# Start-up RMS statistics of layer 0: handing the token sums from PSUM to ScalarE and VectorE

A Trainium2 kernel in raw Bass, reviewed for correctness before it was run.

## The reference

~~~python
import jax
import jax.numpy as jnp
from jax import lax
import numpy as np
D_MODEL = 1024
BATCH = 1
SEQ = 512
DEPTH = 2
DEC_BATCH = 1
DEC_SEQ = 64
PAST_LEN = 128
CHUNK = 64
ML_HEADS = 4
ML_DH = 128
ML_W = ML_HEADS * ML_DH
SG_GROUPS = 4
SG_CHUNK = 128
SG_W = 512
SG_GDIM = SG_W // SG_GROUPS
SW_HEADS = 8
SW_KV = 2
SW_REP = SW_HEADS // SW_KV
SW_DH = 64
SW_W = SW_HEADS * SW_DH
SW_KVW = SW_KV * SW_DH
WINDOW = 128
WIN_CHUNKS = WINDOW // CHUNK
BAND = (WIN_CHUNKS + 1) * CHUNK
ROPE_THETA = 10000.0
FFN_HIDDEN = 2816
N_BRANCH = 3
EPS = 1e-6
SPLIT_SIZES = (ML_W, ML_W, ML_W, ML_W, ML_HEADS, ML_HEADS, SG_W, SG_W, SW_W, SW_KVW, SW_KVW, N_BRANCH * D_MODEL)
D_IN = 4 * ML_W + 2 * ML_HEADS + 2 * SG_W + SW_W + 2 * SW_KVW + N_BRANCH * D_MODEL
kernel_name = 'hybrid_mlstm_gmlp_swa_stream_step'
def rms_norm(x, g):
    xf = x.astype(jnp.float32)
    y = xf * lax.rsqrt(jnp.mean(xf * xf, axis=-1, keepdims=True) + EPS)
    return (y * g.astype(jnp.float32)).astype(x.dtype)
def layer_norm(x, g, b):
    xf = x.astype(jnp.float32)
    mu = jnp.mean(xf, axis=-1, keepdims=True)
    var = jnp.mean(jnp.square(xf - mu), axis=-1, keepdims=True)
    y = (xf - mu) * lax.rsqrt(var + EPS)
    return (y * g.astype(jnp.float32) + b.astype(jnp.float32)).astype(x.dtype)
def rope(x, pos):
    half = x.shape[-1] // 2
    inv = ROPE_THETA ** (-jnp.arange(half, dtype=jnp.float32) / half)
    ang = pos.astype(jnp.float32)[:, None] * inv[None, :]
    cos = jnp.cos(ang)[:, None, :]
    sin = jnp.sin(ang)[:, None, :]
    xf = x.astype(jnp.float32)
    x1, x2 = xf[..., :half], xf[..., half:]
    return jnp.concatenate([x1 * cos - x2 * sin, x1 * sin + x2 * cos], axis=-1).astype(x.dtype)
def split_in(z):
    idx = np.cumsum(np.array(SPLIT_SIZES))[:-1].tolist()
    return jnp.split(z, idx, axis=-1)
def mlstm_chunk(carry, q, k, v, ig, lf):
    C, n, m = carry
    L = q.shape[2]
    b = jnp.cumsum(lf, axis=-1)
    logD = b[..., :, None] - b[..., None, :] + ig[..., None, :]
    logD = jnp.where(jnp.tril(jnp.ones((L, L), bool)), logD, -jnp.inf)
    inter = b + m[..., None]
    m_t = jnp.maximum(inter, jnp.max(logD, axis=-1))
    w_intra = jnp.exp(logD - m_t[..., None])
    w_inter = jnp.exp(inter - m_t)
    s = jnp.einsum('bhtd,bhsd->bhts', q, k) * w_intra
    num = w_inter[..., None] * jnp.einsum('bhtd,bhde->bhte', q, C) + jnp.einsum('bhts,bhse->bhte', s, v)
    den = w_inter * jnp.einsum('bhtd,bhd->bht', q, n) + jnp.sum(s, axis=-1)
    h = num / jnp.maximum(jnp.abs(den), jnp.exp(-m_t))[..., None]
    bL = b[..., -1]
    log_ws = bL[..., None] - b + ig
    m_new = jnp.maximum(bL + m, jnp.max(log_ws, axis=-1))
    decay = jnp.exp(bL + m - m_new)
    ws = jnp.exp(log_ws - m_new[..., None])
    C_new = decay[..., None, None] * C + jnp.einsum('bhs,bhsd,bhse->bhde', ws, k, v)
    n_new = decay[..., None] * n + jnp.einsum('bhs,bhsd->bhd', ws, k)
    return (C_new, n_new, m_new), h
def mlstm_scan(q, k, v, ig, lf):
    B, H, S, _ = q.shape
    nC = S // CHUNK
    def chunks(t):
        return jnp.moveaxis(t.reshape(t.shape[:2] + (nC, CHUNK) + t.shape[3:]), 2, 0)
    init = (jnp.zeros((B, H, ML_DH, ML_DH), jnp.float32),
            jnp.zeros((B, H, ML_DH), jnp.float32),
            jnp.zeros((B, H), jnp.float32))
    state, hs = lax.scan(lambda carry, xs: mlstm_chunk(carry, *xs), init,
                         (chunks(q), chunks(k), chunks(v), chunks(ig), chunks(lf)))
    h = jnp.moveaxis(hs, 0, 2).reshape(B, H, S, ML_DH)
    return h, state
def spatial_gating(u, v, ln_g, ln_b, w_s, b_s, L):
    B, S, _ = v.shape
    vn = layer_norm(v, ln_g, ln_b)
    vc = vn.reshape(B, S // L, L, SG_GROUPS, SG_GDIM)
    w = jnp.where(jnp.tril(jnp.ones((L, L), bool)), w_s[:, :L, :L], 0)
    z = jnp.einsum('gpr,bnrgc->bnpgc', w, vc) + b_s[:, :L].T[None, None, :, :, None]
    return u * z.reshape(B, S, SG_W), vn
def sink_softmax(s, sink):
    mx = jnp.maximum(jnp.max(s, axis=-1, keepdims=True), sink)
    p = jnp.exp(s - mx)
    return p / (jnp.sum(p, axis=-1, keepdims=True) + jnp.exp(sink - mx))
def swa_prompt(q, k, v, sinks):
    B, S = q.shape[:2]
    nC = S // CHUNK
    pad = WIN_CHUNKS * CHUNK
    def bands(t):
        tp = jnp.pad(t, ((0, 0), (pad, 0), (0, 0), (0, 0))).reshape(B, nC + WIN_CHUNKS, CHUNK, SW_KV, SW_DH)
        return jnp.concatenate([tp[:, j:j + nC] for j in range(WIN_CHUNKS + 1)], axis=2)
    kb, vb = bands(k), bands(v)
    qb = q.reshape(B, nC, CHUNK, SW_KV, SW_REP, SW_DH)
    s = jnp.einsum('bcqgrd,bckgd->bcgrqk', qb, kb).astype(jnp.float32) * (SW_DH ** -0.5)
    key_chunk = jnp.arange(nC)[:, None] - WIN_CHUNKS + jnp.arange(BAND)[None, :] // CHUNK
    s = jnp.where((key_chunk >= 0)[None, :, None, None, None, :], s, -jnp.inf)
    sink = sinks.astype(jnp.float32).reshape(SW_KV, SW_REP)[None, None, :, :, None, None]
    p = sink_softmax(s, sink).astype(v.dtype)
    return jnp.einsum('bcgrqk,bckgd->bcqgrd', p, vb).reshape(B, S, SW_W)
def swa_sample(q, k, v, cache_k, cache_v, sinks):
    B, T = q.shape[:2]
    kf = jnp.concatenate([cache_k.astype(k.dtype), k], axis=1)
    vf = jnp.concatenate([cache_v.astype(v.dtype), v], axis=1)
    qb = q.reshape(B, T, SW_KV, SW_REP, SW_DH)
    s = jnp.einsum('bqgrd,bkgd->bgrqk', qb, kf).astype(jnp.float32) * (SW_DH ** -0.5)
    sink = sinks.astype(jnp.float32).reshape(SW_KV, SW_REP)[None, :, :, None, None]
    p = sink_softmax(s, sink).astype(v.dtype)
    return jnp.einsum('bgrqk,bkgd->bqgrd', p, vf).reshape(B, T, SW_W)
def block(x, c, p, pos, st):
    B, S, _ = x.shape
    mod = jax.nn.silu(c) @ p['w_ada'] + p['b_ada']
    sh1, sc1, g1, sh2, sc2, g2 = [t[:, None, :] for t in jnp.split(mod, 6, axis=-1)]
    h = rms_norm(x, p['g_pre_mix']) * (1 + sc1) + sh1
    mq, mk, mv, mo, mi, mf, su, sv, wq, wk, wv, gl = split_in(h @ p['w_in'])
    def heads(t):
        return t.reshape(B, S, ML_HEADS, ML_DH).transpose(0, 2, 1, 3).astype(jnp.float32)
    q = heads(mq)
    k = heads(mk) * (ML_DH ** -0.5)
    v = heads(mv)
    ig = (mi.astype(jnp.float32) + p['b_igate'].astype(jnp.float32)).transpose(0, 2, 1)
    lf = jax.nn.log_sigmoid(mf.astype(jnp.float32) + p['b_fgate'].astype(jnp.float32)).transpose(0, 2, 1)
    if st is None:
        h_ml, (C, n, m) = mlstm_scan(q, k, v, ig, lf)
    else:
        carry = (st[0].astype(jnp.float32), st[1].astype(jnp.float32), st[2].astype(jnp.float32))
        (C, n, m), h_ml = mlstm_chunk(carry, q, k, v, ig, lf)
    h_ml = h_ml.transpose(0, 2, 1, 3).reshape(B, S, ML_W).astype(x.dtype)
    y_ml = jax.nn.sigmoid(mo) * h_ml
    L = SG_CHUNK if st is None else S
    y_sg, v_norm = spatial_gating(su, sv, p['ln_v_g'], p['ln_v_b'], p['w_spatial'], p['b_spatial'], L)
    qs = rope(wq.reshape(B, S, SW_HEADS, SW_DH), pos)
    ks = rope(wk.reshape(B, S, SW_KV, SW_DH), pos)
    vs = wv.reshape(B, S, SW_KV, SW_DH)
    if st is None:
        y_sw = swa_prompt(qs, ks, vs, p['swa_sinks'])
        new_k, new_v = ks[:, -WINDOW:], vs[:, -WINDOW:]
    else:
        y_sw = swa_sample(qs, ks, vs, st[3], st[4], p['swa_sinks'])
        new_k, new_v = ks, vs
    gates = jax.nn.sigmoid(gl).reshape(B, S, N_BRANCH, D_MODEL)
    merged = (gates[:, :, 0] * (y_ml @ p['w_br_mlstm'])
              + gates[:, :, 1] * (y_sg @ p['w_br_gmlp'])
              + gates[:, :, 2] * (y_sw @ p['w_br_swa']))
    x = x + g1 * rms_norm(merged @ p['w_out'], p['g_post_mix'])
    h2 = rms_norm(x, p['g_pre_ffn']) * (1 + sc2) + sh2
    gate, up = jnp.split(h2 @ p['w_ffn_in'], 2, axis=-1)
    f = (jax.nn.silu(gate) * up) @ p['w_ffn_out']
    x = x + g2 * rms_norm(f, p['g_post_ffn'])
    return x, (C, n, m, new_k, new_v, v_norm)
def setup_inputs(seed: int = 0) -> dict:
    key = jax.random.key(seed)
    ks = jax.random.split(key, 32)
    nrm = jax.random.normal
    f32 = jnp.float32
    wc = min(WINDOW, PAST_LEN)
    return {
        'x_prompt': nrm(ks[0], (BATCH, SEQ, D_MODEL), f32),
        'x_sample': nrm(ks[1], (DEC_BATCH, DEC_SEQ, D_MODEL), f32),
        'c_prompt': nrm(ks[2], (BATCH, D_MODEL), f32),
        'c_sample': nrm(ks[3], (DEC_BATCH, D_MODEL), f32),
        'state_mlstm_C': nrm(ks[4], (DEPTH, DEC_BATCH, ML_HEADS, ML_DH, ML_DH), f32) * ML_DH ** -0.5,
        'state_mlstm_n': nrm(ks[5], (DEPTH, DEC_BATCH, ML_HEADS, ML_DH), f32) * 0.5,
        'state_mlstm_m': jax.random.uniform(ks[6], (DEPTH, DEC_BATCH, ML_HEADS), f32, -1.0, 1.0),
        'cache_swa_k': nrm(ks[7], (DEPTH, DEC_BATCH, wc, SW_KV, SW_DH), f32),
        'cache_swa_v': nrm(ks[8], (DEPTH, DEC_BATCH, wc, SW_KV, SW_DH), f32),
        'w_ada': nrm(ks[9], (DEPTH, D_MODEL, 6 * D_MODEL), f32) * 0.5 * D_MODEL ** -0.5,
        'b_ada': nrm(ks[10], (DEPTH, 6 * D_MODEL), f32) * 0.02,
        'g_pre_mix': 1.0 + 0.02 * nrm(ks[11], (DEPTH, D_MODEL), f32),
        'g_post_mix': 1.0 + 0.02 * nrm(ks[12], (DEPTH, D_MODEL), f32),
        'g_pre_ffn': 1.0 + 0.02 * nrm(ks[13], (DEPTH, D_MODEL), f32),
        'g_post_ffn': 1.0 + 0.02 * nrm(ks[14], (DEPTH, D_MODEL), f32),
        'w_in': nrm(ks[15], (DEPTH, D_MODEL, D_IN), f32) * D_MODEL ** -0.5,
        'b_igate': 0.1 * nrm(ks[16], (DEPTH, ML_HEADS), f32),
        'b_fgate': jnp.linspace(3.0, 6.0, ML_HEADS, dtype=f32)[None, :] + 0.1 * nrm(ks[17], (DEPTH, ML_HEADS), f32),
        'ln_v_g': 1.0 + 0.02 * nrm(ks[18], (DEPTH, SG_W), f32),
        'ln_v_b': 0.02 * nrm(ks[19], (DEPTH, SG_W), f32),
        'w_spatial': nrm(ks[20], (DEPTH, SG_GROUPS, SG_CHUNK, SG_CHUNK), f32) * 0.5 * SG_CHUNK ** -0.5,
        'b_spatial': 1.0 + 0.02 * nrm(ks[21], (DEPTH, SG_GROUPS, SG_CHUNK), f32),
        'swa_sinks': 0.5 * nrm(ks[22], (DEPTH, SW_HEADS), f32),
        'w_br_mlstm': nrm(ks[23], (DEPTH, ML_W, D_MODEL), f32) * ML_W ** -0.5,
        'w_br_gmlp': nrm(ks[24], (DEPTH, SG_W, D_MODEL), f32) * SG_W ** -0.5,
        'w_br_swa': nrm(ks[25], (DEPTH, SW_W, D_MODEL), f32) * SW_W ** -0.5,
        'w_out': nrm(ks[26], (DEPTH, D_MODEL, D_MODEL), f32) * D_MODEL ** -0.5,
        'w_ffn_in': nrm(ks[27], (DEPTH, D_MODEL, 2 * FFN_HIDDEN), f32) * D_MODEL ** -0.5,
        'w_ffn_out': nrm(ks[28], (DEPTH, FFN_HIDDEN, D_MODEL), f32) * FFN_HIDDEN ** -0.5,
    }
def reference(x_prompt, x_sample, c_prompt, c_sample, state_mlstm_C, state_mlstm_n, state_mlstm_m,
              cache_swa_k, cache_swa_v, w_ada, b_ada, g_pre_mix, g_post_mix, g_pre_ffn, g_post_ffn,
              w_in, b_igate, b_fgate, ln_v_g, ln_v_b, w_spatial, b_spatial, swa_sinks,
              w_br_mlstm, w_br_gmlp, w_br_swa, w_out, w_ffn_in, w_ffn_out):
    pos_p = jnp.arange(x_prompt.shape[1])
    pos_s = PAST_LEN + jnp.arange(x_sample.shape[1])
    xp, xs = x_prompt, x_sample
    new_p = [[] for _ in range(5)]
    new_s = [[] for _ in range(6)]
    for l in range(DEPTH):
        p = dict(w_ada=w_ada[l], b_ada=b_ada[l], g_pre_mix=g_pre_mix[l], g_post_mix=g_post_mix[l],
                 g_pre_ffn=g_pre_ffn[l], g_post_ffn=g_post_ffn[l], w_in=w_in[l], b_igate=b_igate[l],
                 b_fgate=b_fgate[l], ln_v_g=ln_v_g[l], ln_v_b=ln_v_b[l], w_spatial=w_spatial[l],
                 b_spatial=b_spatial[l], swa_sinks=swa_sinks[l], w_br_mlstm=w_br_mlstm[l],
                 w_br_gmlp=w_br_gmlp[l], w_br_swa=w_br_swa[l], w_out=w_out[l],
                 w_ffn_in=w_ffn_in[l], w_ffn_out=w_ffn_out[l])
        xp, st_p = block(xp, c_prompt, p, pos_p, None)
        xs, st_s = block(xs, c_sample, p, pos_s,
                         (state_mlstm_C[l], state_mlstm_n[l], state_mlstm_m[l], cache_swa_k[l], cache_swa_v[l]))
        for lst, a in zip(new_p, st_p[:5]):
            lst.append(a)
        for lst, a in zip(new_s, st_s):
            lst.append(a)
    C_p, n_p, m_p, k_p, v_p = [jnp.stack(a) for a in new_p]
    C_s, n_s, m_s, k_s, v_s, gv_s = [jnp.stack(a) for a in new_s]
    return (xp, xs, C_p, n_p, m_p, k_p, v_p, C_s, n_s, m_s, k_s, v_s, gv_s)
_drawn_inputs = setup_inputs
def setup_inputs(seed=0):
    import zlib
    import numpy as np
    out = dict(_drawn_inputs(seed))
    spreads = {}
    factors = {'g_post_mix': 4.629,
     'g_pre_ffn': 3.911,
     'g_post_ffn': 5.72,
     'ln_v_g': 2.907,
     'ln_v_b': 2.84,
     'b_spatial': 7.572,
     'swa_sinks': 8.0}
    for name, (base, spread) in spreads.items():
        noise = np.random.default_rng([zlib.crc32(name.encode()), seed]).standard_normal(out[name].shape)
        drawn = base * np.exp(spread * noise) if base else spread * noise
        out[name] = jnp.asarray(drawn.astype(out[name].dtype))
    for name, factor in factors.items():
        out[name] = (out[name] * factor).astype(out[name].dtype)
    return out
~~~

## The kernel before

This version failed with a data race:

~~~text
PsumBankConflict: PSUM bank conflict (core 0): Activation READ(ps) and the earlier DVE READ(ps) both use PSUM bank 0, partitions 0-31, and nothing orders them: the earlier instruction is DVE instruction #25 and engine Activation is only synchronized with DVE instructions through #24. Two engines may not access one 2048-byte PSUM bank within the same 32-partition quadrant at the same time, reads included and whether or not their bytes overlap (here partitions 0-127 on DVE and 0-127 on Activation): the bank is one single-ported RAM per partition and the hardware does not arbitrate. On trn2 the NEFF runs to completion and NRT reports TRAINIUM_NC_ERROR_TYPE_PSUM_COLLISION (NRT_EXEC_COMPLETED_WITH_ERR, code 1004), a colliding read can return corrupted data and a colliding Activation or DVE write is mostly dropped; measured for every pairing of a PE write, an Activation read or write and a DVE read or write in one block, clean across quadrants and across banks. Order the two with a semaphore wait, or put them on different banks. (neuron-cc's scheduler fences such pairs, in a pass concourse does not run; Tile serializes the accesses to each PSUM bank.)
Prior Instruction I-20269 : DVE TensorCopy wait:S[group_done]>=1 out=[dt.float32@u_cols_set:[[15, 128], [1, 5]]] in=[dt.float32@ps_set:[[4096, 128], [1, 5]]]  update:S[dve_step]++1
[cut]
~~~

Parts that the change does not touch are left out, as marked.

~~~python
import numpy as np
import concourse.bass as bass
from concourse import mybir
from contextlib import ExitStack
DEPTH, D, SEQ, DSEQ, PAST = 2, 1024, 512, 64, 128
T = SEQ + DSEQ
HALF = T // 2
KT_ = D // 128
MLH, SGG, SWH, SWD = 4, 4, 8, 64
FFN = 2816
EPS = 1e-6
NTT = SEQ // 128
C_Q, C_K, C_V, C_MO, C_IF, C_SU, C_SV, C_WQ, C_WK, C_WV, C_GL = (
    0, 512, 1024, 1536, 2048, 2056, 2568, 3080, 3592, 3720, 3848)
BLOCKS = (8, 8, 6)
SLOT = 8 * 136
NEG = -1.0e30
ML_SCALE, SW_SCALE = 128 ** -0.5, 64 ** -0.5
WOFF = {0: 0, 1: 512, 3: 896, 2: 1024, 4: 1280}
CO = {}
_at = 0
for _n, _w in (("ident", 128), ("perm", 128), ("mneg", 128), ("ones", 128), ("cos", T),
# ... lines 23 to 25 left out
NCONST = _at
# ... lines 27 to 51 left out
SWA = [(t, g) for t in range(NTT + 1) for g in range(2)]
HALVES = 12
ADA_IN = {(0, a): 0 for a in range(HALVES)}
ADA_IN.update({(1, a): 0 if a < 7 else 1 for a in range(HALVES)})
BACK_IN = {(lm, a): lm if (lm, a) == (1, 6) else i for (lm, a), i in ADA_IN.items()}
IN_P1 = {0: (1, 0), 1: (1, 10)}
BEFORE_FI = {0: {1: (1, 2), 2: (1, 4)}, 1: {}}
STREAM = {0: 3, 1: 4}
AFTER = {0: {"qk3": ((5,), (4,)), "qk4": ((6,), (5,)), "qk5": ((7,), (6,)), "qk6": ((8,), (7,)), "qk7": ((9,), (8,)),
# ... lines 61 to 66 left out
def start_order(l):
    if l == 0:
        return ["n1", "n1b", mod(0, 0), mod(0, 1), "par", mback(0, 0), mback(0, 1), mod(0, 2), mod(0, 3), "wst", "ckt",
                mback(0, 2), mback(0, 3)]
    return ["n1b"]
# ... lines 72 to 79 left out
MIX = []
# ... lines 81 to 94 left out
BRANCHES = (("ml", 0, 0), ("sw", 2, 1), ("sg", 1, 0))
# ... lines 96 to 128 left out
ORDER = [(l, n) for l in range(DEPTH)
         for n in start_order(l) + qk_order(l) + ["wvif"] + after(l, "wvif") + ["wk"] + after(l, "wk") + MIX
         + ffn_order(l)]
G = {n: i for i, n in enumerate(ORDER)}
assert len(G) == len(ORDER)
UNITS = 4
P_QK, P_WVIF, P_WK, P_V, P_MO, P_WQ, P_SU, P_SV, P_BR = 0, 8, 9, 10, 14, 18, 22, 26, 30
P_WO = P_BR + 36
P_FFN = P_WO + 8
NCH = P_FFN + sum(2 * b + 8 for b in BLOCKS)
assert NCH % 2 == 0
CHUNK_OF = {}
# ... lines 141 to 160 left out
PLAIN = {n: i for i, n in enumerate(_plain)}
RAW_LOADS = [NCH // 2 + 1, NCH // 2]
NSLOT = 5
EXTRA_SINCE = {0: {2: None, 3: None, 4: None},
# ... lines 165 to 185 left out
SLOT_OF, PRIOR = slots()
VROW_DMAS, PARAM_DMAS = 5, 10
C_STORES, O_STORES = 18, 5
def build(nc, A, O):
    f32, f32r = mybir.dt.float32, mybir.dt.float32r
    ALU, ACT, AX = mybir.AluOpType, mybir.ActivationFunctionType, mybir.AxisListType
    ds = bass.ds
    ctx = ExitStack()
    with ctx:
        def sb(name, shape, dt=f32):
            return ctx.enter_context(nc.sbuf_tensor(name, shape, dt))
        def sem(name):
            return ctx.enter_context(nc.semaphore(name))
        def overlay(name, size, *uses):
            out = {}
            for use in uses:
                with ExitStack() as s:
                    for n, shape, dt in use:
                        out[n] = s.enter_context(nc.sbuf_tensor(n, shape, dt))
            ctx.enter_context(nc.sbuf_tensor(name, [128, size], f32))
            return out
        RAW = [sb(f"raw{s}", [128, SLOT]) for s in range(2)]
        HI = [sb(f"hi{s}", [128, SLOT], f32r) for s in range(2)]
        LO = [sb(f"lo{s}", [128, SLOT], f32r) for s in range(2)]
        CST = sb("consts", [128, NCONST])
        X = sb("x_resident", [128, KT_, T])
        HP = KT_ * T + 64
# ... lines 213 to 216 left out
        MID = sb("mid", [128, KT_, T])
        TS = sb("tmp", [128, 2, T])
# ... lines 219 to 226 left out
        HX, LX = ({i: r[f"{x}x{i}"] for i in (2, 3, 4)} for x in "hl")
        YH, YL, RA, RB, COUT, XIO = (r[n] for n in ("y_hi", "y_lo", "rows_a", "rows_b", "c_out", "x_io"))
# ... lines 229 to 234 left out
        HA, LA = ({i: r[f"{x}a{i}"] for i in (3, 4)} for x in "hl")
        CKR = r["ckr"][:, :]
        VT, MO, WQ, KALL, ADA = r["v_tok"], r["mo_su"], r["wq"], r["kall"], r["ada"]
# ... lines 238 to 242 left out
        DM, W, YT, KW, SM, PT, SQ, ACC = (r[n] for n in ("dmask", "wdecay", "ytmp", "kw", "sm", "pt", "sq", "acc"))
        VSW = sb("v_swa", [128, 5, 128])
        WST = sb("w_spatial_t", [128, 4, 128])
        C0N = sb("c0_n0", [128, 4, 129])
        KOUT = sb("k_out", [128, 2, 128])
        CV = sb("cache_v", [128, 128])
        BSP = sb("b_spatial", [1, 512])
        VCOL = sb("vcol", [128, 80])
        BIF = sb("b_if", [128, 8])
        SINK = sb("sink", [128, 8])
        IFT = sb("if_tok", [128, 5, 8])
        CS = sb("c_silu", [128, 8, 32])
        CC = sb("c_cols", [128, 16])
        MODS = sb("mod", [128, DEPTH, 6, 8, 2])
        SC = sb("scales", [128, 4, 8, 2])
        AS = sb("a_cols", [128, 5, 4])
        WSC = sb("ws_cols", [128, 5, 4])
        EMC = sb("em_cols", [128, 5, 4])
        DEN = sb("den", [128, 5])
        RC = sb("rstd_cols", [128, 2, 5])
        UC = sb("u_cols", [128, 3, 5])
        EC = sb("eps_col", [128, 1])
        WIN = sb("win", [4, 64])
        DEC = sb("decay", [128, 4])
        M0 = sb("m0", [4, 1])
        NML = sb("neg_m_last", [4, 2])
        MX = sb("mx", [128, 2, 5, 4])
        SCRATCH = sb("scratch", [128, 3])
        BN = sb("bn", [128, 6])
        MV = sb("mean_var", [128, 5, 2])
        LR = sb("ln_rstd", [128, 5])
        K_ = {n: CST[:, a:b] for n, (a, b) in CO.items()}
        IDN, ONES = K_["ident"], K_["ones"]
        SEL = K_["sel"].rearrange("p (h c) -> p h c", h=4)
        QK, SU, YTK = MID, MO, KW
        KA, KB = KALL[:, 1, :], KALL[:, 0, :]
        STG, GT = KOUT, SQ
        ADA_BUF = [ADA[:, 0, :], ADA[:, 1, :], ADA2[:, :], ADA3[:, :]]
        SV = VT[:, :, :, :].rearrange("p t h c -> p (t h c)")[:, 0:2560].rearrange("p (t c) -> p t c", t=5)
        OMID = MID
        LNG, LNB = MID[:, 6, 0:512], MID[:, 7, 0:512]
        WSP, VROWS = VSW[:, 0:4, :], VSW[0:80, 4, :]
        R1, R2 = ACC[:, 0, :], ACC[:, 1, :]
        IG, BC, AR, NM = (RA[:, i, :] for i in range(4))
        EM, WR = RB[:, 0, :], RB[:, 1, :]
        LFT = TS[0:4, 0, :]
        PS = ctx.enter_context(nc.psum_tensor("ps", [128, UNITS, 1024], f32))
# ... lines 290 to 336 left out
        u_ready = event("u_ready", 2)
        root2_ready = event("root2_ready", 2)
        rstd2_ready = event("rstd2_ready", 2)
        r1_used = event("r1_used", 2)
# ... lines 341 to 356 left out
        NS = len(SWA)
# ... lines 358 to 558 left out
        def _(pe):
# ... lines 560 to 571 left out
            for l in range(DEPTH):
# ... lines 573 to 630 left out
                HM = (hmov(HH), hmov(HL))
# ... lines 632 to 640 left out
                def spread(name, j):
                    pe.wait_ge(unit_of(l, name), empty(l, name))
                    for t in range(NTT):
                        pe.matmul(unit(l, name)[:, t * 128:(t + 1) * 128],
                                  RC[:, j, t:t + 1].to_broadcast([128, 128]), IDN, start=True, stop=True)
                    pe.matmul(unit(l, name)[:, 512:576], RC[64:128, j, 4:5].to_broadcast([64, 128]), IDN[64:128, 64:128],
                              start=True, stop=True).then_inc(done_by(name), 1)
                def early_sums(p):
# ... lines 649 to 701 left out
                if l == 0:
                    pe.wait_ge(xsq_added, nth(xsq_added, l, 6))
                    pe.wait_ge(unit_of(l, "n1"), empty(l, "n1"))
                    token_sums("n1", 0, ACC[:, 2, :], True, True).then_inc(done_by("n1"), 1)
                    pe.wait_ge(rstd2_ready, nth(rstd2_ready, 0))
                    spread("n1b", 1)
# ... lines 708 to 778 left out
                def scores(h):
                    n1, n2, n3 = _a(h)
                    pe.wait_ge(unit_of(l, n1), empty(l, n1))
                    pe.wait_ge(rows_ready, nth(rows_ready, l))
                    o = unit(l, n1)
                    pe.matmul(o[:, 0:512], SEL[0:4, h, :], NM[:, 0:512], start=True, stop=True)
                    pe.matmul(o[:, 512:576], SEL[0:4, h, :], NM[:, 512:576], start=True, stop=True)
                    pe.matmul(o[:, 576:640], SEL[0:4, h, :], WIN[:, :], start=True, stop=True).then_inc(done_by(n1), 1)
                    for nm, js in ((n2, (0, 1, 3)), (n3, (2, 4))):
                        pe.wait_ge(unit_of(l, nm), empty(l, nm))
# ... lines 789 to 796 left out
                def outputs(h):
                    n1 = _b(h)[0][0]
                    pe.wait_ge(unit_of(l, n1), empty(l, n1))
                    if apart(l, _a(h)[2], n1):
                        pe.wait_ge(unit_of(l, _a(h)[2]), read(l, _a(h)[2]))
                    for t in range(NTT):
                        c = t * 129 if t < 3 else 512
                        for j in range(t + 1):
                            w0 = WOFF[j] + 128 * (t - j)
                            pe.matmul(unit(l, n1)[:, c:c + 129], W[:, w0:w0 + 128], VT[:, j, h, :],
                                      start=(j == 0), stop=(j == t))
                    o = unit(l, n1)[0:64, 641:770]
                    pe.matmul(o, W[0:64, 1280:1344], VT[0:64, 4, h, :], start=True, stop=False)
                    pe.matmul(o, DM[:, 512:576], C0N[:, h, :], start=False, stop=True).then_inc(done_by(n1), 1)
                def back(h):
                    nm = _b(h)[1][0]
# ... lines 813 to 1064 left out
        def _(act):
# ... lines 1066 to 1068 left out
                m = act.activation(CS[:, :, b], CC[:, 8 * b:8 * b + 8], ACT.Silu)
            m.then_inc(cs_ready, 1)
            for l in range(DEPTH):
                MOD = MODS[:, l]
                def row(name):
                    return A[name][ds(l, 1)]
                def cols(x, k):
                    return x[:, k * T:(k + 1) * T]
                def sqrt(dst, src, root):
                    act.activation(dst, src, ACT.Sqrt, scale=1.0 / D, bias=EC[:, :]).then_inc(root, 1)
                def roots(p):
                    nm = p + "s"
                    act.wait_ge(done_by(nm), done(l, nm))
                    sqrt(RC[:, 0, :], unit(l, nm)[:, 0:5], root1_ready)
                def copy_r1(p):
                    act.wait_ge(r1_used, nth(r1_used, l, p == "p2"))
                    act.activation(R1, unit(l, p + "b")[:, 0:T], ACT.Copy).then_inc(unit_of(l, p + "b"), 1)
                def roots2(l2, j):
                    act.wait_ge(u_ready, nth(u_ready, l2, j) - 1)
                    sqrt(RC[:, 1, :], UC[:, 1, :], root2_ready)
                def copy_r2(l2, nm):
                    if l2 == 0 and nm == "n1b":
                        act.wait_ge(done_by(nm), done(l2, nm))
                    act.activation(R2, unit(l2, nm)[:, 0:T], ACT.Copy).then_inc(unit_of(l2, nm), 1)
                def post_tile(p, k):
                    j, nm = 8 * (p == "p2") + k, f"wo{k}" if p == "p1" else f"fo2_{k}"
                    added = 6 * (p == "p2") + k - 2
                    last = (l, p) == (DEPTH - 1, "p2")
                    if p == "p1":
                        act.wait_ge(done_by(nm), done(l, nm))
                        o = halves(l, nm)
                    else:
                        act.wait_ge(unit_of(l, nm), read(l, nm))
                        o = split2(OMID[:, k, :])
                    if 2 <= k:
                        act.wait_ge(acc1_added, nth(acc1_added, l, added))
                    act.activation(split2(ACC[:, 0, :] if k == 0 else SQ[:, 0, :]), o, ACT.Square).then_inc(osq_ready, 1)
                    g = SC[:, 1 if p == "p1" else 3, k, :]
                    if p == "p1":
                        for a, b, i, j2 in ((0, HALF, 0, 0), (HALF, SEQ, 1, 0), (SEQ, T, 1, 1)):
                            m = act.activation(OMID[:, k, a:b], o[:, i, a - i * HALF:b - i * HALF], ACT.Copy,
                                               scale=g[:, j2:j2 + 1])
                            if a == 0:
                                m.then_inc(act_step, step())
                        m.then_inc(unit_of(l, nm), 1)
                    else:
                        for a, b, j2 in ((0, SEQ, 0), (SEQ, T, 1)):
                            m = act.activation(OMID[:, k, a:b], OMID[:, k, a:b], ACT.Copy, scale=g[:, j2:j2 + 1])
                        m.then_inc(go_ready, 1)
                    if last:
                        return
                    if p == "p1":
                        act.wait_ge(unit_of(l, nm), read(l, nm))
                    else:
                        act.wait_ge(go_ready, nth(go_ready, l, k))
                    if 2 <= k:
                        act.wait_ge(acc3_added, nth(acc3_added, l, added))
                    act.activation(ACC[:, 2, :] if k == 0 else SQ[:, 1, :], OMID[:, k, :], ACT.Square) \
                       .then_inc(gsq_ready, 1)
                def h_hi(first, part):
                    for k in range(8):
                        act.wait_ge(hs_ready, nth(hs_ready, l, first + k))
                        h = cols(HH, k)
                        act.activation(h[:, 0:SEQ], TS[:, k % 2, 0:SEQ], ACT.Identity, bias=MOD[:, part, k, 0:1])
                        act.activation(h[:, SEQ:T], TS[:, k % 2, SEQ:T], ACT.Identity, bias=MOD[:, part, k, 1:2]) \
                           .then_inc(hh_ready, 1)
                        if k == 0 and (l, first) != (0, 0):
                            copy_r2(l, "n2b" if first else "n1b")
                        if k == 0 and first == 8:
                            modulation_tile(IN_P1[l][0], IN_P1[l][1] + 1)
                def modulation_tile(lm, a):
                    nm = mod(lm, a)
                    home = ADA_IN[lm, a]
                    act.wait_ge(done_by(nm), done(home, nm))
                    act.activation(STG[:, a % 2, :], unit(home, nm)[:, 0:128], ACT.Copy) \
                       .then_inc(unit_of(home, nm), 1)
                def modulation_tiles(name):
                    for a in AFTER[l].get(name, ((), ()))[0]:
                        modulation_tile(l, a)
                if l == 0:
                    for k in range(8):
                        if k >= 3:
                            act.wait_ge(xsq_added, nth(xsq_added, l, k - 3))
                        act.activation(ACC[:, 2, :] if k == 0 else SQ[:, k % 2, :], X[:, k, :], ACT.Square) \
                           .then_inc(xsq_ready, 1)
                    act.wait_ge(done_by("n1"), done(l, "n1"))
                    sqrt(RC[:, 1, :], unit(l, "n1")[:, 0:5], root2_ready)
                    copy_r2(0, "n1b")
                    for a in range(4):
                        modulation_tile(0, a)
                h_hi(0, 0)
                if l == 0:
                    modulation_tile(0, 4)
                for i in range(8):
                    act.wait_ge(done_by(f"qk{i}"), done(l, f"qk{i}"))
                    act.activation(QK[:, i, :].rearrange("p (a c) -> p a c", a=2),
                                   halves(l, f"qk{i}"), ACT.Copy).then_inc(unit_of(l, f"qk{i}"), 1)
                    modulation_tiles(f"qk{i}")
                modulation_tiles("wvif")
                def tile(name, dst, func=ACT.Copy, scale=1.0, i=0, c=0):
                    act.wait_ge(done_by(name), done(l, name, c))
                    act.activation(split2(dst), halves(l, name), func, scale=scale).then_inc(unit_of(l, name), 1)
                tile("wk", KA[:, 0:T])
                act.wait_ge(nabs_ready, nth(nabs_ready, l))
                act.activation(LFT, WR, ACT.Exp).then_inc(act_step, step())
                act.wait_ge(act_step, step.all())
                act.activation(WR, LFT, ACT.Ln, bias=1.0).then_inc(sp_ready, 1)
                act.wait_ge(m_ready, nth(m_ready, l))
                act.activation(EM, IG, ACT.Exp, scale=-1.0)
                for j, (a, b) in enumerate(((0, SEQ), (SEQ, T))):
                    act.activation(WR[:, a:b], AR[:, a:b], ACT.Exp, bias=NML[:, j:j + 1])
                act.activation(WIN[:, :], NM[:, SEQ:T], ACT.Exp, bias=M0[:, :]).then_inc(rows_ready, 1)
                for nm, c in (("m_prompt", SEQ - 1), ("m_sample", T - 1)):
                    act.dma_start(O[nm][ds(l, 1)].rearrange("l b (h o) -> (l b h) o", o=1), IG[:, c:c + 1]) \
                       .then_inc(c_stored, 16)
                for h in range(4):
                    if h >= 2:
                        act.wait_ge(done_by(f"vt{h - 2}"), done(l, f"vt{h - 2}"))
                    tile(f"v{h}", TS[:, (h + 1) % 2, :])
                def store_state(h):
                    act.wait_ge(unit_of(l, f"cm{h}"), read(l, f"cm{h}"))
                    for j, w in enumerate(("prompt", "sample")):
                        act.dma_start(O[f"C_{w}"][ds(l, 1), 0, h].rearrange("l d e -> (l d) e"), COUT[:, h, j, 0:128]) \
                           .then_inc(c_stored, 16)
                        act.dma_start(O[f"n_{w}"][ds(l, 1), 0, h].rearrange("l (d o) -> (l d) o", o=1),
                                      COUT[:, h, j, 128:129]).then_inc(c_stored, 16)
                def decay(h):
                    n1 = _a(h)[0]
                    if h == 0:
                        act.wait_ge(unit_of(l, "gt3"), read(l, "gt3"))
                    act.wait_ge(d_ready, nth(d_ready, l, h))
                    for j in range(3):
                        m = act.activation(W[:, WOFF[j] + 128:WOFF[j] + SEQ - 128 * j],
                                           unit(l, n1)[:, 128 * (j + 1):SEQ], ACT.Exp, bias=AS[:, j, h:h + 1])
                    m.then_inc(unit_of(l, n1), 1)
                    for j in range(4):
                        act.activation(W[:, WOFF[j]:WOFF[j] + 128], DM[:, 128 * j:128 * j + 128], ACT.Exp,
                                       bias=AS[:, j, h:h + 1])
                    act.activation(W[0:64, 1280:1344], W[0:64, 1280:1344], ACT.Exp, bias=AS[0:64, 4, h:h + 1]) \
                       .then_inc(w_ready, 1)
                def y_hi(i, src):
                    act.activation(YH[:, i % 4, :], src, ACT.Copy).then_inc(yh_ready, 1)
                def head_hi(h):
                    act.wait_ge(unit_of(l, _b(h)[1][0]), read(l, _b(h)[1][0]))
                    y_hi(h, YT[:, :])
                tile("mo0", MO[:, 0, :], ACT.Tanh, 0.5)
                store_state(0)
                store_state(1)
                tile("mo1", MO[:, 1, :], ACT.Tanh, 0.5)
                store_state(2)
                decay(0)
                tile("mo2", MO[:, 2, :], ACT.Tanh, 0.5)
                store_state(3)
                tile("mo3", MO[:, 3, :], ACT.Tanh, 0.5)
                head_hi(0)
                decay(1)
                tile("wq0", WQ[:, 0, :])
                tile("wq1", WQ[:, 1, :])
                head_hi(1)
                decay(2)
                tile("wq2", WQ[:, 2, :])
                tile("wq3", WQ[:, 3, :])
                head_hi(2)
                decay(3)
                tile("su0", SU[:, 0, :])
                tile("su1", SU[:, 1, :])
                head_hi(3)
                act.wait_ge(unit_of(l, _a(3)[2]), read(l, _a(3)[2]))
                for dst, nm in ((LNG, "ln_v_g"), (LNB, "ln_v_b")):
                    act.dma_start(dst, row(nm).to_broadcast([128, 512])).then_inc(ln_loaded, 16)
                act.wait_ge(rope_ready, nth(rope_ready, l, 0))
                ckt = "ckt+" if l else "ckt"
# ... lines 1241 to 1369 left out
        def _(dve):
            step = Steps()
            RNG = ((0, SEQ, 0), (SEQ, T, 1))
# ... lines 1373 to 1389 left out
            for l in range(DEPTH):
                MOD = MODS[:, l]
# ... lines 1392 to 1425 left out
                def hs(w, k):
                    first, n1 = 8 * w, "n2b" if w else "n1b"
                    if k >= 2:
                        dve.wait_ge(hl_ready, nth(hl_ready, lh, 2 * first + k - 2))
                    if k == 0 and (lh, w) != (0, 0):
                        dve.wait_ge(done_by(n1), done(lh, n1))
                        r = unit(lh, n1)
                    else:
                        dve.wait_ge(unit_of(lh, n1), read(lh, n1))
                        r = R2
                    dve.wait_ge(x_ready, nth(x_ready, lh, first + k))
# ... lines 1437 to 1460 left out
                    if last:
                        return
                    if p == "p1":
                        dve.wait_ge(unit_of(l, nm), read(l, nm))
                    else:
                        dve.wait_ge(go_ready, nth(go_ready, l, k))
                    added = 7 * (p == "p2") + k - 2
                    if k > 1:
                        dve.wait_ge(xgo_added, nth(xgo_added, l, added))
                    m = tt(ACC[:, 1, :] if k == 0 else TS[:, k // 7, :], X[:, k, :], OMID[:, k, :], ALU.mult)
                    if k == 7:
                        m.then_inc(xgo_added, 1)
                    else:
                        m.then_inc(dve_step, step())
                    if 1 <= k < 7:
                        dve.wait_ge(gsq_ready, nth(gsq_ready, l, j))
                        if k > 1:
                            dve.wait_ge(acc3_added, nth(acc3_added, l, 6 * (p == "p2") + k - 2))
                        tt(ACC[:, 2, :], ACC[:, 2, :], SQ[:, 1, :], ALU.add).then_inc(acc3_added, 1)
                        dve.wait_ge(dve_step, step.all())
                        tt(ACC[:, 1, :], ACC[:, 1, :], TS[:, 0, :], ALU.add).then_inc(xgo_added, 1)
                def rstd1(p):
                    nm = p + "s"
                    dve.wait_ge(root1_ready, nth(root1_ready, l, p == "p2"))
                    dve.reciprocal(RC[:, 0, :], RC[:, 0, :]).then_inc(unit_of(l, nm), 1)
                def new_sums(p):
                    nm = p + "t"
                    dve.wait_ge(unit_of(l, p + "s"), read(l, p + "s"))
                    dve.wait_ge(done_by(nm), done(l, nm))
                    tt(UC[:, 2, :], unit(l, nm)[:, 8:13], RC[:, 0, :], ALU.mult).then_inc(dve_step, step())
                    dve.wait_ge(dve_step, step.all())
                    dve.scalar_tensor_tensor(UC[:, 2, :], unit(l, nm)[:, 0:5], 2.0, UC[:, 2, :], ALU.mult, ALU.add) \
                       .then_inc(unit_of(l, nm), 1)
                    dve.wait_ge(unit_of(l, nm), read(l, nm))
                    tt(UC[:, 2, :], UC[:, 2, :], RC[:, 0, :], ALU.mult).then_inc(dve_step, step())
                    dve.wait_ge(dve_step, step.all())
                    tt(UC[:, 0, :], UC[:, 0, :], UC[:, 2, :], ALU.add).then_inc(dve_step, step())
                    dve.wait_ge(dve_step, step.all())
                    dve.tensor_scalar(UC[:, 1, :], UC[:, 0, :], 0.0, None, ALU.max).then_inc(u_ready, 1)
                def rstd2(w):
                    dve.wait_ge(root2_ready, nth(root2_ready, lh, w))
                    dve.reciprocal(RC[:, 1, :], RC[:, 1, :]).then_inc(rstd2_ready, 1)
                def scaled(p, k):
                    nm = p + "b"
                    if k < 2:
                        dve.wait_ge(done_by(nm), done(l, nm))
                        r = unit(l, nm)[:, 0:T]
                    else:
                        dve.wait_ge(unit_of(l, nm), read(l, nm))
                        r = R1
                    m = tt(OMID[:, k, :], OMID[:, k, :], r, ALU.mult)
                    if k == 1:
                        m.then_inc(r1_used, 1)
                    else:
                        m.then_inc(dve_step, step())
                def added(p, k):
                    dve.wait_ge(dve_step, step.all())
                    if k == 1:
                        dve.wait_ge(r1_used, nth(r1_used, l, p == "p2"))
                    tt(X[:, k, :], X[:, k, :], OMID[:, k, :], ALU.add).then_inc(x_ready, 1)
                def boundary(p, w):
                    rstd1(p)
                    new_sums(p)
                    scaled(p, 0)
                    scaled(p, 1)
                    added(p, 0)
                    rstd2(w)
                    added(p, 1)
                    for k in range(8):
                        hs(w, k)
                        if k < 6:
                            scaled(p, k + 2)
                        if k:
                            lo(w, k - 1)
                        if k < 6:
                            added(p, k + 2)
                    lo(w, 7)
                lh = l
                if l == 0:
                    for k in range(1, 8):
                        dve.wait_ge(xsq_ready, nth(xsq_ready, l, k))
                        if k > 1:
                            dve.wait_ge(xsq_added, nth(xsq_added, l, k - 2))
                        tt(ACC[:, 2, :], ACC[:, 2, :], SQ[:, k % 2, :], ALU.add).then_inc(xsq_added, 1)
                    dve.wait_ge(done_by("n1"), done(l, "n1"))
                    dve.tensor_copy(UC[:, 0, :], unit(l, "n1")[:, 0:5]).then_inc(dve_step, step())
                    dve.wait_ge(root2_ready, nth(root2_ready, 0))
                    dve.memset(UC[:, 2, :], 0.0).then_inc(unit_of(l, "n1"), 1)
                    rstd2(0)
                    vector_columns("par")
                    for a in range(4):
                        modulation_part(0, a)
                        if a == 1:
                            param_copies("wst", "ckt")
                    modulation_done(0, 0)
                    modulation_done(0, 1, (0, 48, 1.0))
                    dve.wait_ge(dve_step, step.all())
                    for k in range(8):
                        hs(0, k)
                        if k:
                            lo(0, k - 1)
                    lo(0, 7)
                for i in range(8):
                    for a in AFTER[l].get(f"qk{i}", ((), ()))[1]:
                        modulation_part(l, a)
                dve.memset(VT[:, :, :, 128:129], 1.0).then_inc(dve_step, step())
                if l == 0:
                    modulation_done(0, 2, (1, 56, 0.0))
                    modulation_done(0, 3)
                else:
                    modulation_done(1, 3)
                dve.wait_ge(done_by("wvif"), done(l, "wvif"))
                for t0, t1, c in ((0, 3, 0), (3, 5, 512)):
                    o = unit(l, "wvif")[:, c:c + 136 * (t1 - t0)].rearrange("p (t c) -> p t c", c=136)
                    dve.tensor_copy(VSW[:, t0:t1, :], o[:, :, 0:128]).then_inc(dve_step, step())
                    m = tt(IFT[:, t0:t1, :], o[:, :, 128:136], BIF[:, :].unsqueeze(1).to_broadcast([128, t1 - t0, 8]),
                           ALU.add)
                    if t0 == 0:
                        m.then_inc(dve_step, step())
                m.then_inc(unit_of(l, "wvif"), 1)
                for nm in ("wvif", "wk"):
                    for a in AFTER[l].get(nm, ((), ()))[1]:
                        modulation_part(l, a)
                dve.wait_ge(done_by("gt1"), done(l, "gt1"))
                dve.tensor_copy(IG[:, 0:512], unit(l, "gt1")[0:4, 0:512]).then_inc(dve_step, step())
                dve.tensor_copy(EM[:, 0:512], unit(l, "gt1")[0:4, 512:1024]).then_inc(unit_of(l, "gt1"), 1)
                dve.wait_ge(done_by("gt2"), done(l, "gt2"))
                dve.tensor_copy(IG[:, 512:576], unit(l, "gt2")[0:4, 0:64]).then_inc(dve_step, step())
                dve.tensor_copy(EM[:, 512:576], unit(l, "gt2")[0:4, 512:576]).then_inc(unit_of(l, "gt2"), 1)
                dve.wait_ge(unit_of(l, "gt1"), read(l, "gt1"))
                dve.wait_ge(unit_of(l, "gt2"), read(l, "gt2"))
                dve.scalar_tensor_tensor(WR, EM, -1.0, EM, ALU.mult, ALU.min).then_inc(nabs_ready, 1)
                dve.wait_ge(sp_ready, nth(sp_ready, l))
                dve.scalar_tensor_tensor(LFT, EM, 0.0, WR, ALU.min, ALU.subtract).then_inc(dve_step, step())
                dve.wait_ge(dve_step, step.all())
                for a, b in ((0, SEQ), (SEQ, T)):
                    dve.tensor_tensor_scan(BC[:, a:b], ONES[0:4, 0:1].to_broadcast([4, b - a]), LFT[:, a:b],
                                                0.0, ALU.mult, ALU.add).then_inc(dve_step, step())
                dve.wait_ge(dve_step, step.all())
                tt(AR, IG, BC, ALU.subtract).then_inc(dve_step, step())
                dve.wait_ge(dve_step, step.all())
                dve.tensor_tensor_scan(IG[:, 0:SEQ], AR[:, 0:SEQ], AR[:, 0:SEQ], 0.0, ALU.max, ALU.max).then_inc(dve_step, step())
                dve.tensor_tensor_scan(IG[:, SEQ:T], AR[:, SEQ:T], AR[:, SEQ:T], M0[:, 0:1], ALU.max, ALU.max).then_inc(dve_step, step())
                dve.wait_ge(dve_step, step.all())
                dve.tensor_scalar(NM, IG, -1.0, None, ALU.mult).then_inc(dve_step, step())
                dve.wait_ge(dve_step, step.all())
                tt(IG, IG, BC, ALU.add).then_inc(dve_step, step())
                for j, c in enumerate((SEQ - 1, T - 1)):
                    m = dve.tensor_copy(NML[:, j:j + 1], NM[:, c:c + 1])
                m.then_inc(m_ready, 1)
                def v_copy(h):
                    dve.wait_ge(done_by(f"vt{h}"), done(l, f"vt{h}"))
                    dve.tensor_copy(VT[:, 0:4, h, 0:128], unit(l, f"vt{h}")[:, 0:512].rearrange("p (t c) -> p t c", t=4)) \
                       .then_inc(dve_step, step())
                    dve.tensor_copy(VT[0:64, 4, h, 0:128], unit(l, f"vt{h}")[0:64, 512:640]).then_inc(unit_of(l, f"vt{h}"), 1)
                def weigh_keys(h):
                    nm = f"kt{h}"
                    dve.wait_ge(done_by(nm), done(l, nm))
                    tt(KW[:, 0:4, :], unit(l, nm)[:, 0:512].rearrange("p (t c) -> p t c", t=4),
                            bc(WSC[:, 0:4, h], [128, 4, 128]), ALU.mult).then_inc(dve_step, step())
                    dve.tensor_scalar(KW[0:64, 4, :], unit(l, nm)[0:64, 512:640], WSC[0:64, 4, h:h + 1], None,
                                           ALU.mult).then_inc(unit_of(l, nm), 1)
                def new_state(h):
                    nm = f"cm{h}"
                    dve.wait_ge(done_by(nm), done(l, nm))
                    dve.tensor_copy(COUT[:, h, 0, :], unit(l, nm)[:, 0:129]).then_inc(dve_step, step())
                    dve.scalar_tensor_tensor(COUT[:, h, 1, :], C0N[:, h, :], DEC[:, h:h + 1],
                                                  unit(l, nm)[:, 512:641], ALU.mult, ALU.add).then_inc(unit_of(l, nm), 1)
                modulation_done(l, 4, (2, 64, 1.0))
                if l == 0:
                    modulation_done(0, 5, (3, 72, 0.0))
                dve.wait_ge(done_by("gt3"), done(l, "gt3"))
                o = unit(l, "gt3")
# ... lines 1634 to 1916 left out
_INS = ["x_prompt", "x_sample", "c_prompt", "c_sample", "state_mlstm_C", "state_mlstm_n", "state_mlstm_m",
# ... lines 1918 to 1920 left out
_OUTS = [("y_prompt", (1, SEQ, D)), ("y_sample", (1, DSEQ, D)),
# ... lines 1922 to 1926 left out
def kernel(**inputs):
# ... lines 1928 to 1933 left out
    for name in _INS:
        a = _np.ascontiguousarray(inputs[name])
        arrays[f"in_{name}"] = a
        ins[name] = nc.dram_tensor(f"in_{name}", a.shape, _mybir.dt.from_np(a.dtype), kind="ExternalInput").ap()
    arrays["in_consts"] = constants()
    ins["consts"] = nc.dram_tensor("in_consts", (128, NCONST), _mybir.dt.float32, kind="ExternalInput").ap()
    for name, shape in _OUTS:
        outs[name] = nc.dram_tensor(f"out_{name}", shape, _mybir.dt.float32, kind="ExternalOutput").ap()
# ... lines 1942 to 1945 left out
~~~

## The change

At the start of layer 0, TensorE leaves the per-token sums of x² in the PSUM unit named `n1`. VectorE copies them to `UC[:, 0, :]`, where later boundaries update the sum in place. ScalarE now takes its square root from that SBUF copy, so `n1` has a single PSUM reader and is released by the copy itself. The carrier `memset` of `UC[:, 2, :]` and its extra wait are no longer needed.

~~~diff
--- before.py
+++ after.py
@@ -1150,10 +1150,10 @@
                         if k >= 3:
                             act.wait_ge(xsq_added, nth(xsq_added, l, k - 3))
                         act.activation(ACC[:, 2, :] if k == 0 else SQ[:, k % 2, :], X[:, k, :], ACT.Square) \
                            .then_inc(xsq_ready, 1)
-                    act.wait_ge(done_by("n1"), done(l, "n1"))
-                    sqrt(RC[:, 1, :], unit(l, "n1")[:, 0:5], root2_ready)
+                    act.wait_ge(unit_of(l, "n1"), read(l, "n1"))
+                    sqrt(RC[:, 1, :], UC[:, 0, :], root2_ready)
                     copy_r2(0, "n1b")
                     for a in range(4):
                         modulation_tile(0, a)
                 h_hi(0, 0)
@@ -1542,11 +1542,9 @@
                         if k > 1:
                             dve.wait_ge(xsq_added, nth(xsq_added, l, k - 2))
                         tt(ACC[:, 2, :], ACC[:, 2, :], SQ[:, k % 2, :], ALU.add).then_inc(xsq_added, 1)
                     dve.wait_ge(done_by("n1"), done(l, "n1"))
-                    dve.tensor_copy(UC[:, 0, :], unit(l, "n1")[:, 0:5]).then_inc(dve_step, step())
-                    dve.wait_ge(root2_ready, nth(root2_ready, 0))
-                    dve.memset(UC[:, 2, :], 0.0).then_inc(unit_of(l, "n1"), 1)
+                    dve.tensor_copy(UC[:, 0, :], unit(l, "n1")[:, 0:5]).then_inc(unit_of(l, "n1"), 1)
                     rstd2(0)
                     vector_columns("par")
                     for a in range(4):
                         modulation_part(0, a)
~~~

## The check

The check is the build for the chip, then a run in the instruction-level simulator with its race detector on. The run must end, and the outputs must be finite and agree with the reference within bounds. The ways it can end:

A. it passes
B. a data race: two accesses to the same memory (SBUF, PSUM or DRAM) that nothing orders, a PSUM bank conflict among them
C. a semaphore race: a wait that different increments can meet, or an increment or clear that is not ordered with a wait and can change what the wait sees
D. deadlock or hang: instructions wait on each other for ever, whether the build finds the cycle, the simulator stops, or the run times out
E. NaN or inf turns up in an output or on the way
F. wrong values: finite, but they differ from the reference by more than the check allows
G. a read of memory that was never written or still holds another tile's data, or an access out of bounds
H. the build refuses the kernel: no space, an operand or instruction that the hardware rules do not allow, or a check of the builder such as low-precision accumulation
I. the chip stops the program with an error

## The review, before the run

**PSUM unit `n1`.** The old fault was ScalarE and VectorE both reading `unit(l, "n1")[:, 0:5]` after the same `done_by("n1")`. The Trainium skill's PSUM page counts two concurrent reads of one bank and quadrant as a collision. Now only `dve.tensor_copy(UC[:, 0, :], unit(l, "n1")[:, 0:5])` reads it. The release sits on that instruction, so TensorE cannot refill the unit before the read has completed. Safe.

**Increment count of the unit semaphore.** The old `memset` gave `unit_of(l, "n1")` one increment and the new copy gives one. Every `read` and `empty` value therefore keeps its meaning. The value ScalarE waits for cannot come from a later use, because TensorE refills the unit only after this release.

**`UC[:, 0, :]`.** VectorE writes it, and ScalarE reads it after `act.wait_ge(unit_of(l, "n1"), read(l, "n1"))`. The next write is in `new_sums`. It follows `rstd2(0)`, which waits on `root2_ready`, so the ScalarE read has finished. That chain also orders VectorE behind its own copy, although the copy no longer raises `dve_step`.

**`dve_step`.** One `step()` call and its increment disappear together. Visible waits use `step.all()`, so the count should stay in line.

**The removed `memset`.** The first use of `UC[:, 2, :]` in `new_sums` writes it from `unit(l, nm)[:, 8:13]` times `RC[:, 0, :]`. The zero was never read in the code shown, so no uninitialised read appears.

**Deadlock.** The chain is TensorE `n1`, VectorE copy, ScalarE square root, VectorE reciprocal, TensorE `spread("n1b", 1)`, ScalarE `copy_r2`. Each wait points backwards. The dropped `root2_ready` wait is repeated inside `rstd2(0)`, so the reciprocal still waits.

**Operands.** `sqrt(RC[:, 1, :], UC[:, 0, :], root2_ready)` has the same `[128, 5]` shapes as `roots2`, which reads `UC[:, 1, :]`. `EC` ordering is unchanged, since ScalarE has already synchronised with VectorE through `xsq_added`. The build reached simulation before with the same operand kinds.

**Later boundaries.** The earlier failure came at VectorE instruction #25, so that run says nothing about the code after it.
- `p+"s"` is read in PSUM only by ScalarE, and `p+"t"` only by VectorE.
- `p+"b"` has both readers, but `copy_r1` waits for `r1_used`, which VectorE raises at `scaled(p, 1)`.
- For `n2b` and the later `n1b`, `copy_r2` follows `hs_ready` of tile 0. The line that raises it is hidden.

Event arithmetic:
- `u_ready` increments 1, 2, 3 meet `nth(u_ready, l2, j) - 1`, assuming two per layer: (0,1) gives 1, (1,0) gives 2, (1,1) gives 3.
- `xgo_added` gets six adds plus the `k == 7` product, seven per boundary, which matches `7 * (p == "p2") + k - 2`.
- `acc1_added` and `acc3_added` get six each and use a stride of 6.

**Aliases.** `R1` is `ACC[:, 0, :]` and `R2` is `ACC[:, 1, :]`. Both are overwritten only after the TensorE sums that read them have led to the spread groups.

**Numerics.** U + 2·r·Σ(x·go) + r²·Σgo² is the correct new sum of squares. It is clamped at zero before the root, and epsilon is added there. `spread` takes the last 64 tokens from partitions 64 to 127 of column 4, so all five columns can be fully written.

**Least trust.** The hidden `token_sums` and `early_sums` deserve the least trust. If several column groups stay open in one bank, a `start=True` on one clears the written-bits of the others. A later `start=False` would then overwrite a partial sum. `n1` passes `True, True` and is immune, but the `p1` and `p2` sums probably accumulate over two sources. The lines that set the flags cannot be seen.

The changed code closes every question it raises. The remaining risk is in code the earlier run never reached.

A 0.63, B 0.12, C 0.04, D 0.05, E 0.02, F 0.08, G 0.03, H 0.02, I 0.01

Forecast: A.

## The result

The version failed with a data race.

~~~text
RaceCondition: Single-core race (core 0)
WRITE(v_tok) without proper synchronization with prior op WRITE(ada) that updates ada_loaded0 to 80, but this WRITE only waited on ada_loaded0 >= 64. The prior op is SDMA packets on HWDGE queue of SP (qSPDynamicHW) engines 0,1,2,3,4,5,6,7,8,9,10,11,12,13,14,15 (#44 on engine 0).
Prior Instruction I-113 :  SP DMACopy wait:S[group_done]>=21 out=[dt.float32@ada_set:[[8192, 128], [512, 8], [1, 512]]] in=[dt.float32@in_w_ada_set+5120:[[6144, 128], [786432, 8], [1, 512]]] queue=qSPDynamicHW mode=Copy oob_is_err=True cce_op=AluOpType.bypass single_packet=False ant_dge_precooked=True  update:S[ada_loaded0]+=16
Current Instruction I-20368 : DVE Memset out=[dt.float32@v_tok_set+128:[[2580, 128], [129, 20]]] mode=Const constant=1065353216  update:S[dve_step]++1
~~~

## The repair

A later version passed the same check. Against the failing version:

~~~diff
--- before.py
+++ after.py
@@ -1106,18 +1106,19 @@
                     g = SC[:, 1 if p == "p1" else 3, k, :]
                     if p == "p1":
                         for a, b, i, j2 in ((0, HALF, 0, 0), (HALF, SEQ, 1, 0), (SEQ, T, 1, 1)):
                             m = act.activation(OMID[:, k, a:b], o[:, i, a - i * HALF:b - i * HALF], ACT.Copy,
                                                scale=g[:, j2:j2 + 1])
                             if a == 0:
                                 m.then_inc(act_step, step())
                         m.then_inc(unit_of(l, nm), 1)
                     else:
+                        act.wait_ge(osq_ready, nth(osq_ready, l, j))
                         for a, b, j2 in ((0, SEQ, 0), (SEQ, T, 1)):
                             m = act.activation(OMID[:, k, a:b], OMID[:, k, a:b], ACT.Copy, scale=g[:, j2:j2 + 1])
                         m.then_inc(go_ready, 1)
                     if last:
                         return
                     if p == "p1":
                         act.wait_ge(unit_of(l, nm), read(l, nm))
                     else:
                         act.wait_ge(go_ready, nth(go_ready, l, k))
@@ -1134,18 +1135,21 @@
                            .then_inc(hh_ready, 1)
                         if k == 0 and (l, first) != (0, 0):
                             copy_r2(l, "n2b" if first else "n1b")
                         if k == 0 and first == 8:
                             modulation_tile(IN_P1[l][0], IN_P1[l][1] + 1)
                 def modulation_tile(lm, a):
                     nm = mod(lm, a)
                     home = ADA_IN[lm, a]
                     act.wait_ge(done_by(nm), done(home, nm))
+                    if a >= 2:
+                        older = mback(lm, a - 2)
+                        act.wait_ge(done_by(older), done(BACK_IN[lm, a - 2], older))
                     act.activation(STG[:, a % 2, :], unit(home, nm)[:, 0:128], ACT.Copy) \
                        .then_inc(unit_of(home, nm), 1)
                 def modulation_tiles(name):
                     for a in AFTER[l].get(name, ((), ()))[0]:
                         modulation_tile(l, a)
                 if l == 0:
                     for k in range(8):
                         if k >= 3:
                             act.wait_ge(xsq_added, nth(xsq_added, l, k - 3))
@@ -1555,36 +1559,36 @@
                     dve.wait_ge(dve_step, step.all())
                     for k in range(8):
                         hs(0, k)
                         if k:
                             lo(0, k - 1)
                     lo(0, 7)
                 for i in range(8):
                     for a in AFTER[l].get(f"qk{i}", ((), ()))[1]:
                         modulation_part(l, a)
-                dve.memset(VT[:, :, :, 128:129], 1.0).then_inc(dve_step, step())
                 if l == 0:
                     modulation_done(0, 2, (1, 56, 0.0))
                     modulation_done(0, 3)
                 else:
                     modulation_done(1, 3)
                 dve.wait_ge(done_by("wvif"), done(l, "wvif"))
                 for t0, t1, c in ((0, 3, 0), (3, 5, 512)):
                     o = unit(l, "wvif")[:, c:c + 136 * (t1 - t0)].rearrange("p (t c) -> p t c", c=136)
                     dve.tensor_copy(VSW[:, t0:t1, :], o[:, :, 0:128]).then_inc(dve_step, step())
                     m = tt(IFT[:, t0:t1, :], o[:, :, 128:136], BIF[:, :].unsqueeze(1).to_broadcast([128, t1 - t0, 8]),
                            ALU.add)
                     if t0 == 0:
                         m.then_inc(dve_step, step())
                 m.then_inc(unit_of(l, "wvif"), 1)
                 for nm in ("wvif", "wk"):
                     for a in AFTER[l].get(nm, ((), ()))[1]:
                         modulation_part(l, a)
+                dve.memset(VT[:, :, :, 128:129], 1.0).then_inc(dve_step, step())
                 dve.wait_ge(done_by("gt1"), done(l, "gt1"))
                 dve.tensor_copy(IG[:, 0:512], unit(l, "gt1")[0:4, 0:512]).then_inc(dve_step, step())
                 dve.tensor_copy(EM[:, 0:512], unit(l, "gt1")[0:4, 512:1024]).then_inc(unit_of(l, "gt1"), 1)
                 dve.wait_ge(done_by("gt2"), done(l, "gt2"))
                 dve.tensor_copy(IG[:, 512:576], unit(l, "gt2")[0:4, 0:64]).then_inc(dve_step, step())
                 dve.tensor_copy(EM[:, 512:576], unit(l, "gt2")[0:4, 512:576]).then_inc(unit_of(l, "gt2"), 1)
                 dve.wait_ge(unit_of(l, "gt1"), read(l, "gt1"))
                 dve.wait_ge(unit_of(l, "gt2"), read(l, "gt2"))
                 dve.scalar_tensor_tensor(WR, EM, -1.0, EM, ALU.mult, ALU.min).then_inc(nabs_ready, 1)
~~~

## Which parts matter

Each of these was run through the same check:

- only the part of the repair at lines 1564 to 1564 (from `dve.memset(VT[:, :, :, 128:129], 1.0).then_inc(dve_step, step())`) of the failing version: failed with a data race ("RaceCondition: Single-core race (core 0) / WRITE(k_out) without proper synchronization with prior op READ(k_out) which is PE instruction #963, but this WRITE is only synchronized with PE instructions through #962. / Prior Instruction I-3206 :  PE Matmult wait:S[unit_free2]>=9 out=[dt.float32@ps_set+3072:[[4096, 128], [1, 128]]] in=[dt.float32@consts_set:[[2432, 128], [1, 128]], dt.float32@k_out_set+128:[[256, 128], [1, 128]]] start_tensor_calc=True stop_tensor_calc=True is_transpose=True tile_size=(128, 128) tile_position=(0, 0)  update:S[group_done]++1")
- the repair without its part at lines 1115 to 1115 (from `for a, b, j2 in ((0, SEQ, 0), (SEQ, T, 1)):`) of the failing version: failed with a data race ("RaceCondition: Single-core race (core 0) / WRITE(mid) without proper synchronization with prior op READ(mid) which is Activation instruction #368, but this WRITE is only synchronized with Activation instructions through #366. / Prior Instruction I-19508 : ACT Activation wait:S[unit_free1]>=70 out=[dt.float32@acc_set:[[1728, 128], [1, 576]]] in=[dt.float32@mid_set:[[4608, 128], [1, 576]], 0, 1, 0] func=ActivationFunctionType.Square  update:S[osq_ready]++1")
- the repair without its part at lines 1143 to 1143 (from `act.activation(STG[:, a % 2, :], unit(home, nm)[:, 0:128], ACT.Copy) \`) of the failing version: failed with a data race ("RaceCondition: Single-core race (core 0) / WRITE(k_out) without proper synchronization with prior op READ(k_out) which is PE instruction #963, but this WRITE is only synchronized with PE instructions through #962. / Prior Instruction I-3206 :  PE Matmult wait:S[unit_free2]>=9 out=[dt.float32@ps_set+3072:[[4096, 128], [1, 128]]] in=[dt.float32@consts_set:[[2432, 128], [1, 128]], dt.float32@k_out_set+128:[[256, 128], [1, 128]]] start_tensor_calc=True stop_tensor_calc=True is_transpose=True tile_size=(128, 128) tile_position=(0, 0)  update:S[group_done]++1")
- the repair without its part at lines 1582 to 1582 (from `dve.wait_ge(done_by("gt1"), done(l, "gt1"))`) of the failing version: read memory that it had not written, or went out of bounds ("RuntimeError: Attempt to read data for sbuf tensor v_tok (id: 39) accessed memory that's potentially conflicting with /   - ada (line 204, ")
- only the part of the repair at lines 1115 to 1115 (from `for a, b, j2 in ((0, SEQ, 0), (SEQ, T, 1)):`) of the failing version: failed with a data race, as before
- only the part of the repair at lines 1143 to 1143 (from `act.activation(STG[:, a % 2, :], unit(home, nm)[:, 0:128], ACT.Copy) \`) of the failing version: failed with a data race, as before

## Why

**The fault.** The faulty line is `dve.memset(VT[:, :, :, 128:129], 1.0).then_inc(dve_step, step())`, and the change did not touch it. It puts the ones column into `v_tok`, whose bytes `ada` also uses. `VT, MO, WQ, KALL, ADA` are unpacked from one `r`, and `overlay` gives alternative uses the same bytes. The use lists are left out, but the tool shows the overlap: it reports a WRITE of `v_tok` against a WRITE of `ada`. In another run it calls `v_tok` "potentially conflicting with" `ada`.

**Which load.** The prior DMA reads `in_w_ada_set+5120` with row length 6144. There are 12 halves of 512 columns, so this is half 10 of layer 0, going into `ADA[:, 0, :]`. The memset writes 20 words per partition at a stride of 129, which is the 5 × 4 blocks of `VT`.

**The arithmetic.** Each load adds 16 to `ada_loaded0`. A value of 64 covers four loads and 80 covers the fifth. At the memset, VectorE is ordered only behind the fourth.

The code order fits. The loop over `qk0` to `qk7` has just ended, and its last visible entry, `"qk7": ((9,), (8,))`, gives VectorE part 8. The parts attached to `wvif` and `wk` come after the memset. `modulation_done(0, 5, (3, 72, 0.0))`, for the sixth 1024-column piece (halves 10 and 11), comes later still. So the memset ran while the overlay could still be holding modulation weights.

The earlier version had the same memset in the same place but stopped before it, near VectorE instruction #25. The new `n1` handover did not cause this race, and the old bank conflict did not come back.

**The repair.** The memset moves below `for nm in ("wvif", "wk"): ... modulation_part(l, a)`. VectorE then reaches it only after the remaining parts, and so after whatever those parts wait for.
- The repair without either one of its other two parts, memset moved, does not report `v_tok` and stops at another race. No run has the move alone. The `mback` wait alone still fails as before, and with the move added the run gets past the printed race.
- Only deleting the old memset also gets past it.
- The repair without the reinsertion fails on a read of `v_tok` that conflicts with `ada`. The ones column is needed, so deletion alone is not a repair.

The move gives a real order rather than hiding the access: the write now follows the modulation parts attached to `wvif` and `wk`, and the full version passes under the race detector.

**The other two parts** have nothing to do with this message. Each one alone fails as before. They remove separate races further on:
- `modulation_tile` writes `STG[:, a % 2, :]`, and `STG` is `k_out`. It waited for its own group but not for the TensorE transpose that reads the tile two halves earlier. Without the `mback` wait, the run reports WRITE(k_out) against PE #963, with order only through #962.
- For `p2`, `post_tile` squares `OMID[:, k, :]`, and its next ScalarE instruction scales the same bytes in place. Without the `osq_ready` wait, the run reports WRITE(mid) against the earlier Square (Activation #368, order only through #366).

With both absent ("only 1564"), `k_out` is the race reported.

**Not settled.** The body of `modulation_part` is left out, so the exact wait that covers half 10 cannot be named. The `AFTER` entries for `wvif` and `wk` are also left out. The tool text for `k_out` and `mid` does not print the writing instruction, so naming it rests on the repaired lines.

## On a chip

It could do harm on a chip: a late load could overwrite the ones column that feeds the mLSTM denominators, or the memset could replace modulation weights with 1.0 before they are read. This rests on the shared bytes that the tool reports and on the Trainium skill's page "DMA: Bandwidth & Descriptors", by which data is known to have landed only at the full semaphore count. No chip run is shown, so whether the timing would ever hit the window is open.

## The review in hindsight

The review judged the changed lines correctly and saw that the earlier run "says nothing about the code after it". For that later code it checked PSUM units, event strides, two alias names and the numerics. The step that went wrong is "Aliases", which covers `R1` and `R2` and stops. The `overlay` helper, the line unpacking `VT` and `ADA` from one `r`, and the memset of `VT` above the `wvif` and `wk` modulation parts were all visible, and the memset is never mentioned. The overlay lists are left out, so the overlap could be suspected but not proved.

Two further races, confirmed by the partial runs, were on visible lines. `STG, GT = KOUT, SQ` with `modulation_tile` waiting only on `done_by(nm)` leaves the reuse of a two-slot buffer to order made elsewhere. In `post_tile` for `p2`, a Square reads `OMID[:, k, :]` and the following Copy overwrites it with no wait between them.

The review named open accumulation groups as what it trusted least, and gave B 0.12, although it had noted that the earlier run proved nothing about the code past the first failure.

## What to carry to other kernels

When a repair removes a race that stopped the run early, treat everything after that point as unchecked: here three more races stood behind the first. For memory that two tensors share, list the last load and last read of one tenant, and check that the first write of the next, constant fills included, is ordered by semaphore behind both, with a count that covers the last load and a signal that the last read has finished. For a two-slot staging buffer, find the wait that proves the reader of two uses ago has finished. For an in-place pass, find the wait on the earlier read even when it is on the same engine.
